# A change to a kernel

A Trainium2 kernel in raw Bass. Each change is traced through the code before it is run; then its result is given, and at the end why.

## The inputs

From the reference program:

~~~python
D_MODEL = 2048
BATCH = 1
SEQ = 256
DEPTH = 1
DEC_BATCH = 8
DEC_SEQ = 8
PAST_LEN = 256
PAGE_SIZE = 128
N_HEADS = 16
HEAD_DIM = D_MODEL // N_HEADS
KV_HEADS = 4
Q_PER_KV = N_HEADS // KV_HEADS
IDX_HEADS = 16
IDX_DIM = 64
TOPK_MAX = 256
Q_BLOCK = 64
N_BUCKETS = 32
MAX_DISTANCE = 128
HG_EXPAND = 128
HG_HEADS = D_MODEL // HG_EXPAND
HG_DK = HG_EXPAND
HG_DV = D_MODEL // HG_HEADS
HG_CHUNK = 32
MEM_LEN = 256
X_HEADS = 4
X_HEAD_DIM = D_MODEL // X_HEADS
D_FF = 11 * D_MODEL // 4
CONV_W = 3
EPS = 1e-6
A_WIDTH = N_HEADS * HEAD_DIM
KV_WIDTH = KV_HEADS * HEAD_DIM
B_WIDTH = HG_HEADS * HG_DV
HG_KWIDTH = HG_HEADS * HG_DK
MERGE_WIDTH = A_WIDTH
MIX_SIZES = (A_WIDTH, KV_WIDTH, KV_WIDTH, IDX_HEADS * IDX_DIM, IDX_HEADS, IDX_DIM,
             HG_KWIDTH, HG_KWIDTH, B_WIDTH, B_WIDTH, MERGE_WIDTH, MERGE_WIDTH)
MIX_WIDTH = sum(MIX_SIZES)
kernel_name = 'hybrid_dsa_hgrn2_memxattn_convffn_step'
~~~

The reference program's inputs, by name, type and shape:

~~~text
x_prompt: float32 [1, 256, 2048]
x_sample: float32 [8, 8, 2048]
mem_prompt: float32 [1, 256, 2048]
cache_k: float32 [1, 20, 128, 4, 128]
cache_v: float32 [1, 20, 128, 4, 128]
cache_idx_k: float32 [1, 20, 128, 64]
cache_mem_k: float32 [1, 8, 256, 4, 512]
cache_mem_v: float32 [1, 8, 256, 4, 512]
state_hgrn: float32 [1, 8, 16, 128, 128]
state_conv: float32 [1, 8, 2, 5632]
page_table: int32 [8, 2]
rel_bias: float32 [32, 16]
hg_lb: float32 [2, 2048]
g_pre_mix: float32 [1, 2048]
w_in: float32 [1, 2048, 16464]
hg_norm: float32 [1, 2048]
w_out: float32 [1, 2048, 2048]
g_post_mix: float32 [1, 2048]
g_pre_x: float32 [1, 2048]
g_mem: float32 [1, 2048]
w_xq: float32 [1, 2048, 2048]
w_xk: float32 [1, 2048, 2048]
w_xv: float32 [1, 2048, 2048]
w_xo: float32 [1, 2048, 2048]
g_post_x: float32 [1, 2048]
g_pre_ffn: float32 [1, 2048]
w_up: float32 [1, 2048, 11264]
conv_w: float32 [1, 3, 5632]
conv_b: float32 [1, 5632]
w_down: float32 [1, 5632, 2048]
g_post_ffn: float32 [1, 2048]
~~~

## The kernel

This version passes the check below. Parts that the changes do not touch are left out, as marked.

~~~python
import math
from contextlib import ExitStack
import numpy as np
import concourse.bass as bass
from concourse import mybir
FP32 = mybir.dt.float32
FP32R = mybir.dt.float32r
I32 = mybir.dt.int32
ALU = mybir.AluOpType
ACT = mybir.ActivationFunctionType
AX = mybir.AxisListType
P = 128
D = 2048
KD = D // P
SEQ = 256
DB, DT = 8, 8
NS = DB * DT
T = SEQ + NS
MEM = 256
PAGE = 128
NPG = 2
PAST = PAGE * NPG
POOL = 20
KVH, QPK, H = 4, 4, 16
IDX = 64
L_S = PAST + DT
TOPK_P, TOPK_S = 64, 66
PAD_S = -TOPK_S % 8
NB, NHG = 32, 16
XH, XD = 4, 4
FF = 5632
FT = FF // P
LV = 7
LVS = 3
R = 4
DOWN_K = FT // R
ARENA = 53184 - R * KD * P - KD * T
EPS = 1e-6
NEG = -1e30
O_Q, O_K, O_V, O_IQ, O_IW, O_IK = 0, 2048, 2560, 3072, 4096, 4112
O_HQ, O_HF, O_HI, O_HG, O_GA, O_GB = 4176, 6224, 8272, 10320, 12368, 14416
DIST0 = PAST + DT - 1
NDIST = 392
PAR_ROWS = (P, 120, 88)
PAR_DMAS = 14
BIAS_DMAS = 1 + 2 * H
HEAD_STEPS = 41
def parameter_rows(A):
    vec = [(0, 16 * i, A[n]) for i, n in enumerate(("g_pre_mix", "hg_norm", "g_post_mix", "g_pre_x", "g_mem",
                                                    "g_post_x", "g_pre_ffn", "g_post_ffn"))]
    vec += [(1, 0, A["hg_lb"][0:1]), (1, 16, A["hg_lb"][1:2]), (1, 32, A["conv_b"]), (1, 76, A["conv_w"][0, 0:1]),
            (2, 0, A["conv_w"][0, 1:2]), (2, 44, A["conv_w"][0, 2:3])]
    return [(g, r, v.rearrange("o (k p) -> (o k) p", p=P)) for g, r, v in vec]
CONST = {}
_at = 0
for _name, _cols in (("ident", 128), ("ones", 128), ("level", 8 * 128), ("level_s", 4 * 64), ("causal", 512),
                     ("causal_new", 8), ("other_seq", 64), ("dist", NDIST), ("heads_of", 128),
                     ("w_place", 512), ("spread", 1024), ("scan_keep", T), ("seq_of", 8)):
    CONST[_name] = (_at, _cols)
    _at += _cols
NCONST = _at
def shape_constants():
    c = np.zeros((P, NCONST), np.float32)
    def put(name, a):
        o, n = CONST[name]
        a = np.asarray(a, np.float32).reshape(a.shape[0], n)
        c[:a.shape[0], o:o + n] = a
# ... lines 68 to 99 left out
class Steps:
    def __init__(self, eng, sem):
        self.eng, self.sem, self.base, self.n = eng, sem, 0, 0
    def did(self, ins):
        ins.then_inc(self.sem, 1)
        self.n += 1
    def sync(self):
        self.eng.wait_ge(self.sem, self.base + self.n)
    def then(self, ins):
        self.did(ins)
        self.sync()
    def enter(self, it, per):
        self.start, self.per = self.base + self.n, per
        self.base, self.n = self.start + it * per, 0
    def leave(self, count):
        assert self.n == self.per, (self.n, self.per)
        self.base, self.n = self.start + count * self.per, 0
def hybrid_layer(nc, A, O, const_dram):
    ctx = ExitStack()
    with ctx:
        def sem(name):
            return ctx.enter_context(nc.semaphore(name))
        ds = bass.ds
        ring_at = -(-nc.sbuf_base // 64) * 64
        ring = ctx.enter_context(nc.sbuf_tensor("ring", [P, R, KD, P], FP32))[:]
        h_at = ring_at + 4 * R * KD * P
        hT = ctx.enter_context(nc.sbuf_tensor("h", [P, KD, T], FP32))[:]
        arena_at = h_at + 4 * KD * T
        arena = ctx.enter_context(nc.sbuf_tensor("arena", [P, ARENA], FP32))
        pages = ctx.enter_context(nc.sbuf_tensor("pages", [1, DB * NPG], I32))
        psum = ctx.enter_context(nc.psum_tensor("psum", [P, 8 * 512], FP32))
        bias_dram = nc.dram_tensor("bias_by_distance", (H, P, NDIST), FP32, kind="Internal").ap()
        top = [0]
        def take(*shape):
            n = int(np.prod(shape))
            a = arena[:, top[0]:top[0] + n]
            top[0] += n
            assert top[0] <= ARENA
            if len(shape) == 2:
                a = a.rearrange("p (a b) -> p a b", a=shape[0])
            elif len(shape) == 3:
                a = a.rearrange("p (a b c) -> p a b c", a=shape[0], b=shape[1])
            return a
        def alias(name, offset, *shape):
            return nc.alloc_sbuf_tensor_at(name, [P] + list(shape), FP32R, offset=offset)[:]
        h_lo = alias("h_low", h_at, KD, T)
        w_lo = alias("w_low", ring_at, R, KD, P)
        SPLIT_AT = ARENA - KD * T - 2 * KD * P
        x_hi = alias("x_high", arena_at + 4 * SPLIT_AT, KD, T)
        w_hi = alias("w_high", arena_at + 4 * (SPLIT_AT + KD * T), 2, KD, P)
        def bank(i, n=1):
            return psum[:, 512 * i:512 * (i + n)]
        consts = take(NCONST)
        def const(name, rows=P):
            o, n = CONST[name]
            return consts[0:rows, o:o + n]
        ident, ones = const("ident"), const("ones")
# ... lines 157 to 170 left out
        BASE = top[0]
        G_PRE_MIX, G_HG, G_POST_MIX, G_PRE_X, G_MEM, G_POST_X, G_PRE_FFN, G_POST_FFN = \
# ... lines 173 to 175 left out
        MIX = top[0]
# ... lines 177 to 206 left out
        TA = top[0]
# ... lines 208 to 213 left out
        M_HI = SPLIT_AT + KD * (T - MEM)
# ... lines 215 to 235 left out
        f_k = take(T)
# ... lines 237 to 251 left out
        gate = take(3, T)
# ... lines 253 to 261 left out
        f_e = take(T)
# ... lines 263 to 298 left out
        pcf = take(2, 4)
        x_out = conv_rows
        assert top[0] <= SPLIT_AT
        top[0] = BASE
        y_rows = take(3, D)
        S = {n: sem(n) for n in """
            x_loaded mem_loaded const_loaded par_loaded pages_loaded wik_loaded ikpage_loaded rel_loaded
            slab_used bank_free act_step dve_step pool_step small_set
            sumsq_done var_ready seed_ready diag_ready par_T par_evac lb_max lb_exp
            row_T x_evac h_evac m_evac
            ik_mm ik_evac idx_zero iw_T iw_evac idx_mm idx_free page_T page_evac dup_ready iqs_ready
            sidx_mm sidx_relu sidx_sum selected out_T out_evac out_sent memo_sent
            bias_mm bias_evac bias_stored bias_loaded
            q_staged v_staged bm_ready s_mm s_read s_max s_exp s_prob p_T p_evac pv_mm o_evac
            kv_loaded0 kv_loaded1 kt_T kt_evac b_staged
            f_ready logf_ready d_ready e_ready qk_ready a_mm aT_ready ke_T keN_ready s1_mm s1_ready st_mm
            vm_ready o_mm osq_ready ss_mm v_ready r_seed st_ready state_sent head_done pcol_ready
            sold_loaded0 sold_loaded1
            n_sum n_mm n_var n_seed n_t n_x n_sq n_h slab_hi slab_lo in_hi in_lo h_low v_T v_evac m_high m_low mem_T mem_copied y_high y_low
            kx_loaded0 kx_loaded1 kx_T kx_edve kx_eact kx_used sx_evac sx_T sx_max sx_exp sx_prob sx_pT sx_pevac
            px_max px_exp px_prob px_T px_evac vx_mm vx_evac
            conv_loaded conv_T conv_evac ctx_ready c_ready g_ready y_done cn_T cn_evac xo_T xo_edve xo_eact final_sent
            """.split()}
        N = type("Semaphores", (), S)
        slab_ready = [sem(f"slab{j}_ready") for j in range(R)]
        kv_loaded = [N.kv_loaded0, N.kv_loaded1]
        sold_loaded = [N.sold_loaded0, N.sold_loaded1]
        kx_loaded = [N.kx_loaded0, N.kx_loaded1]
        w_in = A["w_in"][0].rearrange("(k p) n -> p k n", p=P)
        B_IQ, B_K, B_V, B_QQ, B_MEM = 0, 8, 12, 16, 32
        B_HG = 64
        B_OUT = B_HG + 6 * NHG
        B_XQ, B_XO = B_OUT + KD, B_OUT + 2 * KD
        B_UP = B_XO + KD
        B_DOWN = B_UP + 2 * FT
        B_END = B_DOWN + R * KD
        IN_HG, IN_OUT = 0, 4
        IN_XQ = IN_OUT + 4
        IN_XO = IN_XQ + KD
        IN_UP = IN_XO + 4
        FREE = 2
        ATT_S = float(P) ** -0.5
        X_S = float(512) ** -0.5
        TOK = [(0, P), (P, P), (SEQ, NS)]
# ... lines 343 to 358 left out
        def two_back(it, per, g):
            return it * per + max(g - 1, 0)
        block = ctx.enter_context(nc.Block())
        @block.sync
        def _(sp):
# ... lines 364 to 366 left out
            def slab(s, j, src):
                sp.wait_ge(N.slab_used, s - (R - 1))
                sp.dma_start(ring[:, j], src).then_inc(slab_ready[j], 16)
            def stretch(s0, tiles, w, col):
                with sp.Fori(0, tiles // R) as it:
                    for j in range(R):
                        slab(it * R + s0 + j, j, w[:, :, ds(it * (R * P) + col + j * P, P)])
# ... lines 374 to 383 left out
            with sp.Fori(0, NHG // 2) as it:
                for e in range(2):
                    for g, col in enumerate((O_HF, O_HQ, O_HI, O_HG, O_GA, O_GB)):
                        n = 6 * e + g
                        slab(it * 12 + B_HG + n, n % R, w_in[:, :, ds(it * (2 * P) + col + e * P, P)])
                        if g == 4:
                            sp.wait_ge(N.head_done, two_back(it, 2, e))
                            sp.dma_start(s_old[:, e], hg_in[ds(it * 2 + e, 1)].rearrange("o c b v -> (o c) b v"))\
                              .then_inc(sold_loaded[e], 16)
            stretch(B_OUT, 16, A["w_out"][0].rearrange("(k p) n -> p k n", p=P), 0)
            sp.wait_ge(N.head_done, NHG)
            sp.wait_ge(N.state_sent, 32 * NHG)
            for n in range(2):
# ... lines 397 to 441 left out
        def _(pe):
            mm, tr = nc.tensor.matmul, nc.tensor.transpose
            def project(s0, tiles, rhs, n=T):
                with pe.Fori(0, tiles // R) as it:
                    for j in range(R):
                        pe.wait_ge(slab_ready[j], it * 16 + 16 * (s0 // R + 1))
                        pe.wait_ge(N.bank_free, it * R + s0 + j + FREE - 1)
                        for k in range(KD):
                            last = mm(bank(j % 2)[:, 0:n], ring[:, j, k, :], rhs[:, k, :], start=k == 0, stop=k == KD - 1)
                        last.then_inc(N.slab_used, 1)
            def three_products(j, n, lo, split, count):
                out = bank(j % 2)[:, 0:T]
                pe.wait_ge(N.slab_hi, n)
                for k in range(KD):
                    mm(out, w_hi[:, j % 2, k, :], x_hi[:, k, :], start=k == 0, stop=False)
                pe.wait_ge(N.slab_lo, n)
                for k in range(KD):
                    mm(out, w_lo[:, j, k, :], x_hi[:, k, :], start=False, stop=False)
                pe.wait_ge(split, count)
                for k in range(KD):
                    last = mm(out, w_hi[:, j % 2, k, :], lo[:, k, :], start=False, stop=k == KD - 1)
                return last
            def project_split(s0, tiles, lo, split, count):
                with pe.Fori(0, tiles // R) as it:
                    for j in range(R):
                        pe.wait_ge(N.bank_free, it * R + s0 + j + FREE - 1)
                        three_products(j, it * R + s0 - B_MEM + j + 1, lo, split, count).then_inc(N.slab_used, 1)
            def project_rows(s_ready, j, free, xx, tiles):
                pe.wait_ge(slab_ready[j], s_ready)
                pe.wait_ge(N.bank_free, free)
                for m, (t0, rows) in enumerate(tiles):
                    for k in range(KD):
                        last = mm(bank(j % 2)[0:rows, m * P:(m + 1) * P], xx[:, k, t0:t0 + rows], ring[:, j, k, :],
                                  start=k == 0, stop=k == KD - 1)
                last.then_inc(N.slab_used, 1)
# ... lines 477 to 535 left out
            def sample_scores(b):
                if b >= 2:
                    pe.wait_ge(N.sidx_relu, b - 1)
                mm(bank(6 + b % 2)[:, 0:L_S], iq_s[:, b], ik_all[:, b], start=True, stop=True).then_inc(N.sidx_mm, 1)
            def sample_sum(b):
                pe.wait_ge(N.sidx_relu, b + 1)
                mm(bank(2)[0:NS, 0:L_S], w_sel[:, b], relu_s[:, b % 2], start=b == 0, stop=b == DB - 1)\
                    .then_inc(N.sidx_sum, 1)
# ... lines 544 to 558 left out
            def memory_tile(it, i):
                n, j, out = it * R + i, i % R, bank(i % 2)[:, 0:MEM]
                pe.wait_ge(N.bank_free, it * R + i + B_MEM + FREE - 1)
                pe.wait_ge(N.slab_hi, n + 1)
                for k in range(KD):
                    mm(out, w_hi[:, j % 2, k, :], m_hi[:, k, :], start=k == 0, stop=False)
                pe.wait_ge(N.slab_lo, n + 1)
                for k in range(KD):
                    mm(out, w_lo[:, j, k, :], m_hi[:, k, :], start=False, stop=False)
                for k in range(KD):
                    last = mm(out, w_hi[:, j % 2, k, :], m_lo[:, k, :], start=False, stop=k == KD - 1)
                last.then_inc(N.slab_used, 1)
            def memory_T(it, i):
                pe.wait_ge(N.bank_free, it * R + i + B_MEM + FREE + 1)
                pe.wait_ge(N.mem_copied, it * R + max(i - 1, 0))
                for m in range(2):
                    last = tr(bank(2 + i % 2)[:, m * P:(m + 1) * P], mf[:, i % 2, m * P:(m + 1) * P], ident)
                last.then_inc(N.mem_T, 1)
# ... lines 577 to 586 left out
            def scores(it, g):
                pe.wait_ge(N.s_read, two_back(it, QPK, g))
                b = bank(2 + g % 2)
                mm(b[:, 0:P], qs[:, g, 0:P], kT[:, ds(it, 1), 0:P].rearrange("p o k -> p (o k)"), start=True, stop=True)
                mm(b[:, P:3 * P], qs[:, g, P:SEQ], kT[:, ds(it, 1), 0:SEQ].rearrange("p o k -> p (o k)"),
                   start=True, stop=True).then_inc(N.s_mm, 1)
            def weigh(it, g):
                pe.wait_ge(N.s_prob, it * QPK + g + 1)
                pe.wait_ge(N.p_evac, two_back(it, QPK, g))
                b = bank(4 + g % 2)
                for i, (src) in enumerate((0, P, 2 * P)):
                    last = tr(b[:, i * P:(i + 1) * P], prob[:, g % 2, src:src + P], ident)
                last.then_inc(N.p_T, 1)
                pe.wait_ge(N.p_evac, it * QPK + g + 1)
                pe.wait_ge(N.o_evac, two_back(it, QPK, g))
                o = bank(6 + g % 2)
                mm(o[:, 0:SEQ], vs[:, 0], probT[:, g % 2, 0:SEQ], start=True, stop=False)
                mm(o[:, P:SEQ], vs[:, 1], probT[:, g % 2, SEQ:384], start=False, stop=True).then_inc(N.pv_mm, 1)
# ... lines 605 to 653 left out
            def head(it, e):
                k1 = it * 2 + e + 1
                def tile(g):
                    n = 6 * e + g
                    pe.wait_ge(N.bank_free, it * 12 + B_HG + n + FREE - 1)
                    return n % R, it * 12 + B_HG - B_MEM + n + 1
                def project_one(g):
                    three_products(*tile(g), h_lo, N.in_lo, 4).then_inc(N.slab_used, 1)
                project_one(0)
                project_one(1)
                project_one(2)
                project_one(3)
                pe.wait_ge(N.head_done, it * 2 + e)
                pe.wait_ge(N.bank_free, it * 12 + B_HG + 6 * e + 3 + FREE)
                for m, (t0, rows) in enumerate(TOK):
                    last = tr(bank(7)[0:rows, m * P:(m + 1) * P], vf[:, t0:t0 + rows], ident)
                last.then_inc(N.v_T, 1)
                project_one(4)
                pe.wait_ge(N.qk_ready, k1)
                for b in range(2):
                    c = slice(b * P, (b + 1) * P)
                    for l in range(LV + 1):
                        kk, qq = (lev[:, l, c], levq[:, l, c]) if l < LV else (f_k[:, c], hq[:, c])
                        last = mm(bank(2 + 2 * b + l // 4)[:, (l % 4) * P:(l % 4 + 1) * P], kk, qq, start=True, stop=True)
                    last.then_inc(N.a_mm, 1)
                for l in range(LVS + 1):
                    kk, qq = (lev[:, l, SEQ:T], levq[:, l, SEQ:T]) if l < LVS else (f_k[:, SEQ:T], hq[:, SEQ:T])
                    last = mm(bank(6)[0:NS, l * NS:(l + 1) * NS], kk, qq, start=True, stop=True)
                last.then_inc(N.a_mm, 1)
                pe.wait_ge(N.v_evac, k1)
                for m, (t0, rows) in enumerate(TOK):
                    last = tr(bank(7)[0:rows, m * P:(m + 1) * P], ke[:, t0:t0 + rows], ident)
                last.then_inc(N.ke_T, 1)
                project_one(5)
                pe.wait_ge(N.keN_ready, k1)
                pe.wait_ge(N.aT_ready, k1)
                mm(bank(4)[:, 0:P], keN[:, 0], vh[:, 0], start=True, stop=True).then_inc(N.s1_mm, 1)
                mm(bank(5)[:, 0:P], keN[:, 1], vh[:, 1], start=True, stop=True)
                pe.wait_ge(N.vm_ready, k1)
                for i in range(2):
                    last = mm(bank(2 + i)[:, 0:512], keN[0:NS, 2], v_m[0:NS, 4 * i:4 * i + 4, :], start=True, stop=True)
                last.then_inc(N.st_mm, 1)
                o = bank(6)
                mm(o[:, 0:P], vh[:, 0], a_T[:, 0], start=True, stop=True)
                mm(o[:, P:SEQ], vh[:, 1], a_T[:, 1], start=True, stop=False)
                pe.wait_ge(N.s1_ready, k1)
                mm(o[:, P:SEQ], s1, qb[:, P:SEQ], start=False, stop=True)
                mm(o[:, SEQ:T], vh[0:NS, 2], a_T[0:NS, 2, 0:NS], start=True, stop=False, skip_group_check=True)
                pe.wait_ge(sold_loaded[e], it * 16 + 16)
                for b in range(DB):
                    c = slice(SEQ + b * DT, SEQ + (b + 1) * DT)
                    last = mm(o[:, c], s_old[:, e, b], qb[:, c], start=False, stop=b == DB - 1, skip_group_check=True)
                last.then_inc(N.o_mm, 1)
                pe.wait_ge(N.osq_ready, k1)
                mm(bank(7)[:, 0:T], ones, osq, start=True, stop=True).then_inc(N.ss_mm, 1)
            pe.wait_ge(N.in_hi, IN_OUT)
            with pe.Fori(0, NHG // 2) as it:
                head(it, 0)
                head(it, 1)
            def norm_sums(i, pre):
                pe.wait_ge(N.n_sum, i + 1)
                mm(bank(2)[:, 0:T], ones, sqacc, start=True, stop=True).then_inc(N.n_mm, 1)
                if pre:
                    for f in range(KD):
                        pe.wait_ge(N.n_sq, i * KD + f + 1)
                        last = mm(bank(3)[:, 0:T], ones, sqbuf[:, f % 2], start=f == 0, stop=f == KD - 1)
                        last.then_inc(N.n_mm, 1)
            pe.wait_ge(N.head_done, NHG)
            pe.wait_ge(N.in_hi, IN_XQ)
            project_split(B_OUT, 16, zq_lo, N.in_lo, 8)
            norm_sums(0, True)
            pe.wait_ge(N.in_hi, IN_XO)
            project_split(B_XQ, 16, h_lo, N.h_low, KD)
            pe.wait_ge(N.bank_free, B_XQ + KD + FREE)
            def chunk_T(c, e):
                for dt in range(XD):
                    last = tr(bank(2 + c % 2)[:, dt * P:(dt + 1) * P],
                              kx[:, e, c % 2, (c // 2) * 512 + dt * P:(c // 2) * 512 + (dt + 1) * P], ident)
                last.then_inc(N.kx_T, 1)
            def chunk_evac_wait(half, c):
                pe.wait_ge(N.kx_eact if c % 2 else N.kx_edve, half + c // 2 + 1)
            def sample_chunk(it, e, c):
                chunk_evac_wait((it * 2 + e) * 4, c)
                x, mt = c // 2, c % 2
                for dt in range(XD):
                    last = mm(bank(0)[:, ds(it * 64 + mt * 256 + e * 32 + x * 8, 8)], kxT[:, mt, dt],
                              qx[:, 4 * x + dt, ds(it * 16 + SEQ + e * DT, DT)], start=dt == 0, stop=dt == XD - 1)
                if c == 7:
                    last.then_inc(N.kx_used, 1)
# ... lines 743 to 750 left out
            def prompt_chunk(c):
                chunk_evac_wait(32, c)
                x, mt = c // 2, c % 2
                for qt in range(2):
                    for dt in range(XD):
                        last = mm(bank(4 + 2 * qt + x // 2)[:, (x % 2) * 256 + mt * P:(x % 2) * 256 + (mt + 1) * P],
                                  qx[:, 4 * x + dt, qt * P:(qt + 1) * P], kxT[:, mt, dt], start=dt == 0, stop=dt == XD - 1)
                if c == 7:
                    last.then_inc(N.kx_used, 1)
# ... lines 760 to 817 left out
            with pe.Fori(0, KD // 2) as it:
                for e in range(2):
                    pe.wait_ge(N.bank_free, it * 2 + B_DOWN + e + FREE - 1)
                    pe.wait_ge(slab_ready[0], it * 32 + 16 * (B_DOWN // R + e + 1))
                    for k in range(DOWN_K):
# ... lines 823 to 853 left out
        def _(dve):
            V = nc.vector
            st = Steps(dve, N.dve_step)
            def refine(r, v, tmp):
                st.then(V.tensor_tensor(tmp, r, r, ALU.mult))
                st.then(V.tensor_tensor(tmp, tmp, v, ALU.mult))
                st.then(V.tensor_scalar(tmp, tmp, -0.5, 1.5, ALU.mult, ALU.add))
                return V.tensor_tensor(r, r, tmp, ALU.mult)
# ... lines 862 to 896 left out
            dve.wait_ge(N.idx_zero, 2)
            dve.wait_ge(N.bank_free, 8 + FREE)
            for par_, off in ((0, 0), (1, 64)):
                rows = slice(off, off + 64)
# ... lines 901 to 923 left out
            def top(w, rounds, rows):
                for _ in range(rounds):
                    st.then(V.max(best[0:rows], w))
                    st.then(V.match_replace(w, best[0:rows], w, -3e38))
# ... lines 928 to 950 left out
            def slab_low(n, j):
                dve.wait_ge(N.slab_hi, n - B_MEM + 1)
                V.tensor_tensor(w_lo[:, j], ring[:, j], w_hi[:, j % 2].bitcast(FP32), ALU.subtract).then_inc(N.slab_lo, 1)
# ... lines 954 to 964 left out
            def logits(it, g):
                dve.wait_ge(N.s_mm, it * QPK + g + 1)
                dve.wait_ge(N.bm_ready, it * 8 + 2 * g + 2)
                V.scalar_tensor_tensor(logit[:, g % 2], bank(2 + g % 2)[:, 0:384], ATT_S, bm[:, g % 2], ALU.mult, ALU.add)\
                    .then_inc(N.s_read, 1)
                dve.wait_ge(N.s_read, it * QPK + g + 1)
                st.did(V.tensor_reduce(smx[:, g, 0:1], logit[:, g % 2, 0:P], AX.X, ALU.max, negate=True))
                V.tensor_reduce(smx[:, g, 1:2], logit[:, g % 2, P:384], AX.X, ALU.max, negate=True).then_inc(N.s_max, 1)
            def normalise(it, g):
                dve.wait_ge(N.s_exp, it * QPK + g + 1)
                st.then(V.reciprocal(smx[:, 4 + g, 2:4], smx[:, g, 2:4]))
                st.did(V.tensor_scalar(prob[:, g % 2, 0:P], prob[:, g % 2, 0:P], smx[:, 4 + g, 2:3], None, ALU.mult))
                V.tensor_scalar(prob[:, g % 2, P:384], prob[:, g % 2, P:384], smx[:, 4 + g, 3:4], None, ALU.mult)\
                    .then_inc(N.s_prob, 1)
# ... lines 979 to 1003 left out
            def input_low(src, lo, q0, n0):
                for q in range(4):
                    c = slice(4 * q, 4 * q + 4)
                    dve.wait_ge(N.in_hi, n0 + q + 1)
                    V.tensor_tensor(lo[:, c], src[:, c], x_hi[:, c].bitcast(FP32), ALU.subtract).then_inc(N.in_lo, 1)
            for j in range(2):
                slab_low(B_HG + j, j)
            input_low(hT, h_lo, 0, IN_HG)
            def bcast(a, n):
                return a.rearrange("p (o t) -> p o t", o=1).broadcast_to([P, n, a.shape[1]])
            def head(it, e, last_head=False):
                k1 = it * 2 + e + 1
                s0 = it * 12 + B_HG + 6 * e + FREE
                def low(g):
                    n = 6 * e + g + 2
                    slab_low(it * 12 + B_HG + n, n % R)
                dve.wait_ge(N.bank_free, s0 + 1)
                dve.wait_ge(N.pcol_ready, k1)
                st.then(V.tensor_scalar(f_e, f_e, 1.0, None, ALU.add))
                st.then(V.reciprocal(f_k, f_e))
                V.tensor_scalar(f_e, f_k, pcol[:, 1:2], pcol[:, 0:1], ALU.mult, ALU.add).then_inc(N.f_ready, 1)
                dve.wait_ge(N.f_ready, k1)
                st.did(V.tensor_scalar(f_k, f_e, -1.0, 1.0, ALU.mult, ALU.add))
                low(1)
                dve.wait_ge(N.logf_ready, k1)
                st.then(V.tensor_tensor_scan(f_b, const("scan_keep"), eb, 0.0, ALU.mult, ALU.add))
                for l in range(LV):
                    w, half = (T if l < LVS else SEQ), 2 ** l
                    segs = w // (2 * half)
                    b4 = f_b[:, 0:w].rearrange("p (s u h) -> p s u h", u=2, h=half)
                    d4 = lev[:, l, 0:w].rearrange("p (s u h) -> p s u h", u=2, h=half)
                    mid = b4[:, :, 0, half - 1:half].broadcast_to([P, segs, half])
                    st.did(V.tensor_tensor(d4[:, :, 0, :], mid, b4[:, :, 0, :], ALU.subtract))
                    st.did(V.tensor_tensor(d4[:, :, 1, :], b4[:, :, 1, :], mid, ALU.subtract))
                for c0, c1, w in ((0, SEQ, P), (SEQ, T, DT)):
# ... lines 1039 to 1041 left out
                    if c0 == 0:
                        st.did(last)
                last.then_inc(N.d_ready, 1)
                low(2)
                dve.wait_ge(N.e_ready, k1)
                dve.wait_ge(N.bank_free, s0 + 2)
                st.did(V.tensor_tensor(levq[:, 0:LVS], lev[:, 0:LVS], bcast(hq, LVS), ALU.mult))
# ... lines 1049 to 1051 left out
                st.did(V.tensor_tensor(ke, ke, f_k, ALU.mult))
                V.tensor_tensor(qb[:, P:T], eb[:, P:T], hq[:, P:T], ALU.mult).then_inc(N.qk_ready, 1)
                low(3)
                for b in range(3):
                    rows, nl, w = (P, LV + 1, P) if b < 2 else (NS, LVS + 1, NS)
                    src = (bank(2 + 2 * b, 2) if b < 2 else bank(6)[0:NS, 0:nl * NS]).rearrange("p (l t) -> p l t", l=nl)
                    am = a_m.rearrange("p l t -> p (l t)")[0:rows, 0:nl * w].rearrange("p (l t) -> p l t", l=nl)
                    dve.wait_ge(N.a_mm, it * 6 + 3 * e + b + 1)
                    st.then(V.tensor_tensor(am, src, level if b < 2 else level_s, ALU.mult))
                    last = V.tensor_reduce(a_T[0:rows, b, 0:w], am.rearrange("p l t -> p t l"), AX.X, ALU.add)
                    if b < 2:
                        st.then(last)
                last.then_inc(N.aT_ready, 1)
                low(4)
                dve.wait_ge(N.bank_free, s0 + 6)
                st.then(V.tensor_scalar(gate[:, 0:2], gate[:, 0:2], 1.0, None, ALU.add))
                st.then(V.scalar_tensor_tensor(gate[:, 1], gate[:, 2], 1.0, gate[:, 1], ALU.add, ALU.mult))
                st.then(V.reciprocal(gate[:, 0:2], gate[:, 0:2]))
                dve.wait_ge(N.st_mm, k1)
                dve.wait_ge(N.s1_ready, k1)
                dve.wait_ge(N.state_sent, it * 64 + 32 * e)
                dve.wait_ge(sold_loaded[e], it * 16 + 16)
                st.did(V.scalar_tensor_tensor(s2, s1, eb[:, SEQ - 1:SEQ], bank(5)[:, 0:P], ALU.mult, ALU.add))
                for b in range(DB):
                    at = SEQ + (b + 1) * DT
                    last = V.scalar_tensor_tensor(s_new[:, b], s_old[:, e, b], eb[:, at - 1:at],
                                                  bank(2 + b // 4)[:, (b % 4) * P:(b % 4 + 1) * P], ALU.mult, ALU.add)
                last.then_inc(N.st_ready, 1)
                low(5)
                dve.wait_ge(N.ss_mm, k1)
                V.tensor_scalar(osq, bank(7)[:, 0:T], 1.0 / P, EPS, ALU.mult, ALU.add).then_inc(N.v_ready, 1)
                dve.wait_ge(N.r_seed, k1)
                dve.wait_ge(N.v_ready, k1)
                st.then(refine(o_r, osq, ntmp))
                if not last_head:
                    low(6)
                st.then(V.tensor_tensor(o_n, bank(6)[:, 0:T], o_r, ALU.mult))
                st.then(V.scalar_tensor_tensor(o_n, o_n, pcol[:, 2:3], hgr, ALU.mult, ALU.mult))
                st.then(V.tensor_tensor(o_n, o_n, gate[:, 1], ALU.mult))
                st.then(V.tensor_tensor(gate[:, 0], gate[:, 0], zq[:, ds(it * 2 + e, 1)].rearrange("p o t -> p (o t)"), ALU.mult))
                V.tensor_tensor(zq[:, ds(it * 2 + e, 1)].rearrange("p o t -> p (o t)"), gate[:, 0], o_n, ALU.add)\
                    .then_inc(N.head_done, 1)
            slab_low(B_HG + 2, 2)
            with dve.Fori(0, NHG // 2 - 1) as it:
                st.enter(it, 2 * HEAD_STEPS)
                head(it, 0)
                head(it, 1)
            st.leave(NHG // 2 - 1)
            head(NHG // 2 - 1, 0)
            head(NHG // 2 - 1, 1, last_head=True)
            dve.wait_ge(N.head_done, NHG)
            def squares_split(s0):
                st.then(V.memset(sqacc, 0.0))
                def four(it):
                    for j in range(R):
                        y = hT[:, ds(it * R + j, 1)].rearrange("p o t -> p (o t)")
                        dve.wait_ge(N.bank_free, it * R + s0 + FREE + j + 1)
                        st.then(V.tensor_tensor(ntmp, y, y, ALU.mult))
                        st.then(V.tensor_tensor(sqacc, sqacc, ntmp, ALU.add))
                        slab_low(it * R + s0 + j + 2, (j + 2) % R)
# ... lines 1112 to 1138 left out
            def evac_even(it, e, n0):
                for c in range(0, 8, 2):
                    cc = n0 + c if it is None else it * 16 + 8 * e + c
                    dve.wait_ge(N.kx_T, cc + 1)
                    V.tensor_copy(kxT[:, 0].rearrange("p a b -> p (a b)"), bank(2)).then_inc(N.kx_edve, 1)
# ... lines 1144 to 1153 left out
            for qt in range(2):
                s3 = bank(4 + 2 * qt, 2).rearrange("p (x m) -> p x m", x=XH)
                st.then(V.tensor_reduce(smx2[:, qt, :], s3, AX.X, ALU.max, negate=True))
                V.tensor_scalar(smx2[:, 2 + qt, :], smx2[:, qt, :], X_S, None, ALU.mult).then_inc(N.px_max, 1)
            dve.wait_ge(N.sx_T, 1)
            s3 = bank(1).rearrange("p (r m) -> p r m", r=2)
            st.then(V.tensor_reduce(smx2[:, 6, 0:2], s3, AX.X, ALU.max, negate=True))
            V.tensor_scalar(smx2[:, 6, 2:4], smx2[:, 6, 0:2], X_S, None, ALU.mult).then_inc(N.sx_max, 1)
            for qt in range(2):
                dve.wait_ge(N.px_exp, 4 * qt + 4)
# ... lines 1164 to 1168 left out
            for rt in range(2):
                V.tensor_scalar(px[:, rt], px[:, rt], smx2[:, 6, rt:rt + 1], None, ALU.mult).then_inc(N.sx_prob, 1)
            for j in range(2):
                slab_low(B_XO + j, j)
# ... lines 1173 to 1181 left out
            def conv_gate(it, e, more):
# ... lines 1183 to 1185 left out
                dve.wait_ge(N.ctx_ready, it * 4 + 2 * e + 2)
                dve.wait_ge(N.bank_free, it * 4 + B_UP + 2 * e + 1 + FREE)
                ap = a_ext[:, e, 0:SEQ + 2]
                asm = a_ext[:, e, SEQ + 2:].rearrange("p (b t) -> p b t", t=DT + 2)
# ... lines 1190 to 1219 left out
            with dve.Fori(0, KD // 2) as it:
                st.enter(it, 4)
                for e in range(2):
# ... lines 1223 to 1226 left out
                    y = hT[:, ds(it * 2 + e, 1)].rearrange("p o t -> p (o t)")
                    dve.wait_ge(N.bank_free, it * 2 + B_DOWN + FREE + e + 1)
                    st.then(V.tensor_tensor(ntmp, y, y, ALU.mult))
                    st.then(V.tensor_tensor(sqacc, sqacc, ntmp, ALU.add))
# ... lines 1231 to 1239 left out
        def _(act):
            F = nc.scalar.activation
            st = Steps(act, N.act_step)
            act.dma_start(consts, const_dram).then_inc(N.const_loaded, 16)
            def met():
                act.wait_ge(N.const_loaded, 16)
# ... lines 1246 to 1257 left out
            st.then(F(small[:, 16:21], small[:, 8:13], ACT.Ln))
            F(small[:, 24:29], small[:, 16:21], ACT.Exp, scale=-0.5).then_inc(N.seed_ready, 1)
            act.wait_ge(N.lb_max, 1)
            F(sqbuf[:, 0, 16:48], sqbuf[:, 0, 16:48], ACT.Exp).then_inc(N.lb_exp, 1)
            act.wait_ge(N.par_evac, 1)
            for f in range(KD):
# ... lines 1264 to 1266 left out
                act.wait_ge(N.row_T, 3 * f + 2)
                F(hT[:, f], bank(2 + f % 2)[:, 0:T], ACT.Copy, scale=G_PRE_MIX[:, f:f + 1]).then_inc(N.h_evac, 1)
                act.wait_ge(N.row_T, 3 * f + 3)
                F(mT[:, f], bank(4 + f % 2)[:, 0:MEM], ACT.Copy, scale=G_MEM[:, f:f + 1]).then_inc(N.m_evac, 1)
            def evacuate(s0, tiles, dst, n=T):
                with act.Fori(0, tiles // 2) as it:
                    for e in range(2):
                        act.wait_ge(N.slab_used, it * 2 + s0 + e + 1)
                        met()
                        F(dst[:, ds(it * 2 + e, 1), 0:n].rearrange("p o t -> p (o t)"), bank(e)[:, 0:n], ACT.Copy)\
                            .then_inc(N.bank_free, 1)
# ... lines 1278 to 1283 left out
            act.wait_ge(N.ik_mm, 2)
            F(iwT[0:H], bank(3)[0:H, 0:T], ACT.Copy, scale=(IDX ** -0.5) * (H ** -0.5)).then_inc(N.ik_evac, 1)
            evacuate(B_K, 4, kT)
            for j in range(R):
# ... lines 1288 to 1307 left out
            def slab_high(j, ready):
                act.wait_ge(slab_ready[j], ready)
                F(w_hi[:, j % 2], ring[:, j], ACT.Copy).then_inc(N.slab_hi, 1)
            def first_highs(n):
                for j in range(2):
                    slab_high(j, 16 * (n // R + 1))
# ... lines 1314 to 1319 left out
            def memory_evac(it, i, more=True):
                act.wait_ge(N.slab_used, it * R + i + B_MEM + 1)
                F(mf[:, i % 2], bank(i % 2)[:, 0:MEM], ACT.Copy).then_inc(N.bank_free, 1)
                if more:
                    slab_high((i + 2) % R, it * 16 + 16 * ((B_MEM + i + 2) // R + 1))
            def memory_rows(it, i):
                act.wait_ge(N.mem_T, it * R + i + 1)
                F(mem_out[:, :, i * P:(i + 1) * P], bank(2 + i % 2)[:, 0:2 * P].rearrange("p (m c) -> p m c", m=2), ACT.Copy)\
                    .then_inc(N.mem_copied, 1)
            def send(it, dst, col):
                act.wait_ge(N.mem_copied, it * R + R)
                act.dma_start(dst[:, :, ds(col, 512)], mem_out).then_inc(N.memo_sent, 16)
# ... lines 1332 to 1349 left out
            def exps(it, g):
                act.wait_ge(N.s_max, it * QPK + g + 1)
                act.wait_ge(N.p_T, two_back(it, QPK, g))
                F(prob[:, g % 2, 0:P], logit[:, g % 2, 0:P], ACT.Exp, bias=smx[:, g, 0:1], accum_out=smx[:, g, 2:3])
                F(prob[:, g % 2, P:384], logit[:, g % 2, P:384], ACT.Exp, bias=smx[:, g, 1:2],
                  accum_out=smx[:, g, 3:4]).then_inc(N.s_exp, 1)
            def copies(it, g):
                act.wait_ge(N.p_T, it * QPK + g + 1)
                F(probT[:, g % 2], bank(4 + g % 2)[:, 0:384], ACT.Copy).then_inc(N.p_evac, 1)
                met()
                act.wait_ge(N.pv_mm, it * QPK + g + 1)
                F(zq[:, ds(it * QPK + g, 1), 0:SEQ].rearrange("p o t -> p (o t)"), bank(6 + g % 2)[:, 0:SEQ], ACT.Copy)\
                    .then_inc(N.o_evac, 1)
# ... lines 1363 to 1394 left out
                def four(it, last):
                    for j in range(R):
                        n = s0 + j + 2
                        act.wait_ge(N.slab_used, it * R + s0 + j + 1)
                        met()
                        F(dst[:, ds(it * R + j, 1), 0:T].rearrange("p o t -> p (o t)"), bank(j % 2)[:, 0:T], ACT.Copy)\
                            .then_inc(N.bank_free, 1)
                        if j < 2 or not last:
                            slab_high(n % R, it * 16 + 16 * (n // R + 1))
# ... lines 1404 to 1407 left out
            def input_high(src, heads=0):
                for q in range(4):
                    if heads:
                        act.wait_ge(N.head_done, heads * (q + 1))
                    F(x_hi[:, 4 * q:4 * q + 4], src[:, 4 * q:4 * q + 4], ACT.Copy).then_inc(N.in_hi, 1)
            act.wait_ge(N.o_evac, H + DB)
            first_highs(B_HG)
            input_high(hT)
            def head(it, e):
                k1 = it * 2 + e + 1
                s0 = it * 12 + B_HG + 6 * e
                def high(g):
                    n = B_HG + 6 * e + g + 2
                    slab_high(n % R, it * 48 + 16 * (n // R + 1))
                def b(g):
                    return bank((6 * e + g) % 2)
                act.wait_ge(N.slab_used, s0 + 1)
                F(f_e, b(0)[:, 0:T], ACT.Exp, scale=-1.0).then_inc(N.bank_free, 1)
                high(0)
                act.wait_ge(N.slab_used, s0 + 2)
                F(hq, b(1)[:, 0:T], ACT.Copy).then_inc(N.bank_free, 1)
                high(1)
                act.wait_ge(N.f_ready, k1)
                F(eb, f_e, ACT.Ln).then_inc(N.logf_ready, 1)
                act.wait_ge(N.slab_used, s0 + 3)
                act.wait_ge(N.head_done, it * 2 + e)
                F(vf, b(2)[:, 0:T], ACT.Copy).then_inc(N.bank_free, 1)
                high(2)
                act.wait_ge(N.d_ready, k1)
                st.did(F(lev[:, 0:LVS], lev[:, 0:LVS], ACT.Exp))
                st.did(F(lev[:, LVS:LV, 0:SEQ], lev[:, LVS:LV, 0:SEQ], ACT.Exp))
                st.did(F(ke, ke, ACT.Exp))
                F(eb, f_b, ACT.Exp).then_inc(N.e_ready, 1)
                act.wait_ge(N.slab_used, s0 + 4)
                st.did(F(hgr, b(3)[:, 0:T], ACT.Copy))
                F(gate[:, 2], b(3)[:, 0:T], ACT.Exp, scale=-1.0).then_inc(N.bank_free, 1)
                act.wait_ge(N.v_T, k1)
                st.did(F(vh[:, 0:2], bank(7)[:, 0:2 * P].rearrange("p (m c) -> p m c", m=2), ACT.Copy))
                F(vh[0:NS, 2], bank(7)[0:NS, 2 * P:3 * P], ACT.Copy).then_inc(N.v_evac, 1)
                high(3)
                act.wait_ge(N.slab_used, s0 + 5)
                F(gate[:, 0], b(4)[:, 0:T], ACT.Exp, scale=-1.0).then_inc(N.bank_free, 1)
                high(4)
                act.wait_ge(N.ke_T, k1)
                st.did(F(keN[:, 0:2], bank(7)[:, 0:2 * P].rearrange("p (m c) -> p m c", m=2), ACT.Copy))
                F(keN[0:NS, 2], bank(7)[0:NS, 2 * P:3 * P], ACT.Copy).then_inc(N.keN_ready, 1)
                act.wait_ge(N.slab_used, s0 + 6)
                F(gate[:, 1], b(5)[:, 0:T], ACT.Exp, scale=-1.0).then_inc(N.bank_free, 1)
                high(5)
                act.wait_ge(N.s1_mm, k1)
                F(s1, bank(4)[:, 0:P], ACT.Copy).then_inc(N.s1_ready, 1)
                act.wait_ge(N.o_mm, k1)
                F(osq, bank(6)[:, 0:T], ACT.Square).then_inc(N.osq_ready, 1)
                act.wait_ge(N.v_ready, k1)
                st.then(F(o_r, osq, ACT.Ln))
                F(o_r, o_r, ACT.Exp, scale=-0.5).then_inc(N.r_seed, 1)
            with act.Fori(0, NHG // 2) as it:
                st.enter(it, 2 * 7)
                head(it, 0)
                head(it, 1)
            st.leave(NHG // 2)
            def seed(nv):
                act.wait_ge(N.n_var, nv)
                st.then(F(rstd, var, ACT.Ln))
                F(rstd, rstd, ACT.Exp, scale=-0.5).then_inc(N.n_seed, 1)
            def norm(i, nv, mmv, pre):
                seed(nv)
                if pre:
                    for f in range(KD):
                        act.wait_ge(N.n_x, i * KD + f + 1)
                        if f >= 2:
                            act.wait_ge(N.n_mm, mmv + f - 1)
                        F(sqbuf[:, f % 2], xT[:, f], ACT.Square).then_inc(N.n_sq, 1)
                    seed(nv + 1)
                    for f in range(KD):
                        act.wait_ge(N.n_h, i * KD + f + 1)
                        F(x_hi[:, f], hT[:, f], ACT.Copy).then_inc(N.in_hi, 1)
# ... lines 1485 to 1491 left out
            def evac_odd(it, e, n0):
                for c in range(1, 8, 2):
                    cc = n0 + c if it is None else it * 16 + 8 * e + c
                    act.wait_ge(N.kx_T, cc + 1)
                    F(kxT[:, 1].rearrange("p a b -> p (a b)"), bank(3), ACT.Copy).then_inc(N.kx_eact, 1)
# ... lines 1497 to 1502 left out
            for qt in range(2):
                act.wait_ge(N.px_max, qt + 1)
                for x in range(XH):
                    F(pp[:, qt, x], bank(4 + 2 * qt + x // 2)[:, (x % 2) * MEM:(x % 2 + 1) * MEM], ACT.Exp,
                      bias=smx2[:, 2 + qt, x:x + 1], scale=X_S, accum_out=smx2[:, 4 + qt, x:x + 1]).then_inc(N.px_exp, 1)
            act.wait_ge(N.sx_max, 1)
            for rt in range(2):
# ... lines 1510 to 1531 left out
            def conv_input(it, e, more):
# ... lines 1533 to 1546 left out
                act.wait_ge(N.c_ready, it * 2 + e + 1)
                act.wait_ge(N.bank_free, s0 + 2 + FREE)
                F(gl[:, e], cv[:, e], ACT.Gelu_apprx_tanh).then_inc(N.g_ready, 1)
            with act.Fori(0, FT // 2 - 1) as it:
# ... lines 1551 to 1554 left out
            def down_high(it, e, j):
                act.wait_ge(slab_ready[j], it * 32 + 16 * (B_DOWN // R + e + 1))
                act.wait_ge(N.slab_used, it * 8 + B_DOWN + 4 * e + (-1, 0, 2)[j - 1])
                F(wd_hi[:, (3 * e + j) % 2], ring[:, j, 0:DOWN_K], ACT.Copy).then_inc(N.slab_hi, 1)
# ... lines 1559 to 1580 left out
        def _(pool):
            G = nc.gpsimd
# ... lines 1583 to 1595 left out
            pool.wait_ge(N.out_evac, 5)
            pool.wait_ge(N.bank_free, B_QQ + FREE)
            for dst, src in ((new_k, key_out[:, 0:2]), (new_ks, key_out[0:NS, 2]), (new_v, vN[:, 0:2]),
                             (new_vs, vN[0:NS, 2]), (new_ik, ik_out[:, 0:2]), (new_iks, ik_out[0:NS, 2])):
# ... lines 1600 to 1605 left out
            def table(offset, ap):
                return bass.AP(tensor=bias_dram.tensor, offset=offset, ap=ap)
# ... lines 1608 to 1616 left out
            def page_loads(pool_it, e, first):
                for pg in range(NPG):
                    at = pool_it * 4 + (2 * e + pg) if not first else 2 * e + pg
                    src = pages[0:1, ds(at, 1)] if not first else pages[0:1, at:at + 1]
                    page = pool.value_load(src, min_val=0, max_val=POOL - 1)
                    for buf, cache in ((k_page, "cache_k"), (v_page, "cache_v")):
                        pool.dma_start(buf[:, e, pg, :], A[cache][0][ds(page, 1)].rearrange("o s h d -> (o s) (h d)"))\
                            .then_inc(kv_loaded[e], 16)
            def bias_and_mask(it):
                for g in range(QPK):
                    pool.wait_ge(N.s_read, two_back(it, QPK, g))
                    hrow = toep[:, ds(it * QPK + g, 1), :].rearrange("p o k -> p (o k)")
                    G.tensor_tensor(bm[:, g % 2, 0:P], hrow[:, P:SEQ], sel_p[:, 0, 0:P], ALU.add).then_inc(N.bm_ready, 1)
                    G.tensor_tensor(bm[:, g % 2, P:384], hrow, sel_p[:, 1, :], ALU.add).then_inc(N.bm_ready, 1)
# ... lines 1631 to 1640 left out
            with pool.Fori(0, NHG // 2) as it:
                for e in range(2):
                    k1 = it * 2 + e + 1
                    pool.wait_ge(N.head_done, it * 2 + e)
                    pool.wait_ge(N.o_evac, H + DB)
                    G.tensor_copy(pcol, head_par[:, ds(it * 2 + e, 1), :].rearrange("p o c -> p (o c)"))\
                        .then_inc(N.pcol_ready, 1)
                    pool.wait_ge(N.v_evac, k1)
                    G.tensor_tensor(v_m[0:NS], vh[0:NS, 2].rearrange("p (o v) -> p o v", o=1).broadcast_to([NS, DB, P]),
                                    const("seq_of", NS).rearrange("p (b o) -> p b o", o=1).broadcast_to([NS, DB, P]),
                                    ALU.mult).then_inc(N.vm_ready, 1)
                    pool.wait_ge(N.st_ready, k1)
                    pool.dma_start(hg_out_p[ds(it * 2 + e, 1)].rearrange("o c v -> (o c) v"), s2).then_inc(N.state_sent, 16)
                    pool.dma_start(hg_out_s[ds(it * 2 + e, 1)].rearrange("o c b v -> (o c) b v"), s_new)\
                        .then_inc(N.state_sent, 16)
            def h_low(n0):
                for f in range(KD):
                    pool.wait_ge(N.in_hi, n0 + f + 1)
                    G.tensor_tensor(h_lo[:, f], hT[:, f], x_hi[:, f].bitcast(FP32), ALU.subtract).then_inc(N.h_low, 1)
            def add_residual(i):
                for f in range(KD):
                    pool.wait_ge(N.n_t, i * KD + f + 1)
                    G.tensor_tensor(xT[:, f], xT[:, f], hT[:, f], ALU.add).then_inc(N.n_x, 1)
# ... lines 1664 to 1679 left out
OUT_SHAPES = {
# ... lines 1681 to 1687 left out
def kernel(**inputs):
# ... lines 1689 to 1692 left out
    for name, a in list(inputs.items()) + [("shape_constants", shape_constants())]:
        a = np.ascontiguousarray(a)
        arrays["in_" + name] = a
        A[name] = nc.dram_tensor("in_" + name, a.shape, mybir.dt.from_np(a.dtype), kind="ExternalInput").ap()
    O = {n: nc.dram_tensor("out_" + n, s, FP32, kind="ExternalOutput").ap() for n, s in OUT_SHAPES.items()}
# ... lines 1698 to 1701 left out
~~~

## The check

Each version is built for the chip and then run in the instruction-level simulator with its race detector on. The run must end, and the outputs must be finite and agree with the reference within bounds. A version can fail by a data race, a semaphore race, a deadlock, NaN or inf, wrong values, a read of memory that it has not written, or a refusal by the build. The simulator fills memory that was never written with NaN and refuses most reads of bytes that still belong to an earlier tile.

## Change 1, to the kernel above

~~~diff
--- before.py
+++ after.py
@@ -44,7 +44,7 @@
 PAR_ROWS = (P, 120, 88)
 PAR_DMAS = 14
 BIAS_DMAS = 1 + 2 * H
-HEAD_STEPS = 41
+HEAD_STEPS = 36
 def parameter_rows(A):
     vec = [(0, 16 * i, A[n]) for i, n in enumerate(("g_pre_mix", "hg_norm", "g_post_mix", "g_pre_x", "g_mem",
                                                     "g_post_x", "g_pre_ffn", "g_post_ffn"))]
@@ -311,7 +311,7 @@
             bias_mm bias_evac bias_stored bias_loaded
             q_staged v_staged bm_ready s_mm s_read s_max s_exp s_prob p_T p_evac pv_mm o_evac
             kv_loaded0 kv_loaded1 kt_T kt_evac b_staged
-            f_ready logf_ready d_ready e_ready qk_ready a_mm aT_ready ke_T keN_ready s1_mm s1_ready st_mm
+            f_gate gate_log gate_sum gate_ready f_ready logf_ready d_ready e_ready qk_ready a_mm aT_ready ke_T keN_ready s1_mm s1_ready st_mm
             vm_ready o_mm osq_ready ss_mm v_ready r_seed st_ready state_sent head_done pcol_ready
             sold_loaded0 sold_loaded1
             n_sum n_mm n_var n_seed n_t n_x n_sq n_h slab_hi slab_lo in_hi in_lo h_low v_T v_evac m_high m_low mem_T mem_copied y_high y_low
@@ -1019,8 +1019,7 @@
                     slab_low(it * 12 + B_HG + n, n % R)
                 dve.wait_ge(N.bank_free, s0 + 1)
                 dve.wait_ge(N.pcol_ready, k1)
-                st.then(V.tensor_scalar(f_e, f_e, 1.0, None, ALU.add))
-                st.then(V.reciprocal(f_k, f_e))
+                dve.wait_ge(N.f_gate, k1)
                 V.tensor_scalar(f_e, f_k, pcol[:, 1:2], pcol[:, 0:1], ALU.mult, ALU.add).then_inc(N.f_ready, 1)
                 dve.wait_ge(N.f_ready, k1)
                 st.did(V.tensor_scalar(f_k, f_e, -1.0, 1.0, ALU.mult, ALU.add))
@@ -1064,9 +1063,8 @@
                 last.then_inc(N.aT_ready, 1)
                 low(4)
                 dve.wait_ge(N.bank_free, s0 + 6)
-                st.then(V.tensor_scalar(gate[:, 0:2], gate[:, 0:2], 1.0, None, ALU.add))
-                st.then(V.scalar_tensor_tensor(gate[:, 1], gate[:, 2], 1.0, gate[:, 1], ALU.add, ALU.mult))
-                st.then(V.reciprocal(gate[:, 0:2], gate[:, 0:2]))
+                dve.wait_ge(N.gate_log, k1)
+                V.tensor_tensor(gate[:, 1], gate[:, 1], gate[:, 2], ALU.add).then_inc(N.gate_sum, 1)
                 dve.wait_ge(N.st_mm, k1)
                 dve.wait_ge(N.s1_ready, k1)
                 dve.wait_ge(N.state_sent, it * 64 + 32 * e)
@@ -1087,6 +1085,7 @@
                     low(6)
                 st.then(V.tensor_tensor(o_n, bank(6)[:, 0:T], o_r, ALU.mult))
                 st.then(V.scalar_tensor_tensor(o_n, o_n, pcol[:, 2:3], hgr, ALU.mult, ALU.mult))
+                dve.wait_ge(N.gate_ready, k1)
                 st.then(V.tensor_tensor(o_n, o_n, gate[:, 1], ALU.mult))
                 st.then(V.tensor_tensor(gate[:, 0], gate[:, 0], zq[:, ds(it * 2 + e, 1)].rearrange("p o t -> p (o t)"), ALU.mult))
                 V.tensor_tensor(zq[:, ds(it * 2 + e, 1)].rearrange("p o t -> p (o t)"), gate[:, 0], o_n, ALU.add)\
@@ -1423,6 +1422,9 @@
                     return bank((6 * e + g) % 2)
                 act.wait_ge(N.slab_used, s0 + 1)
                 F(f_e, b(0)[:, 0:T], ACT.Exp, scale=-1.0).then_inc(N.bank_free, 1)
+                act.wait_ge(N.bank_free, s0 + FREE + 1)
+                st.then(F(f_e, f_e, ACT.Ln, bias=ones[:, 0:1]))
+                F(f_k, f_e, ACT.Exp, scale=-1.0).then_inc(N.f_gate, 1)
                 high(0)
                 act.wait_ge(N.slab_used, s0 + 2)
                 F(hq, b(1)[:, 0:T], ACT.Copy).then_inc(N.bank_free, 1)
@@ -1453,16 +1455,21 @@
                 F(keN[0:NS, 2], bank(7)[0:NS, 2 * P:3 * P], ACT.Copy).then_inc(N.keN_ready, 1)
                 act.wait_ge(N.slab_used, s0 + 6)
                 F(gate[:, 1], b(5)[:, 0:T], ACT.Exp, scale=-1.0).then_inc(N.bank_free, 1)
+                act.wait_ge(N.bank_free, s0 + FREE + 6)
+                F(gate, gate, ACT.Ln, bias=ones[:, 0:1]).then_inc(N.gate_log, 1)
                 high(5)
                 act.wait_ge(N.s1_mm, k1)
                 F(s1, bank(4)[:, 0:P], ACT.Copy).then_inc(N.s1_ready, 1)
                 act.wait_ge(N.o_mm, k1)
                 F(osq, bank(6)[:, 0:T], ACT.Square).then_inc(N.osq_ready, 1)
+                act.wait_ge(N.gate_sum, k1)
+                F(gate[:, 0:2], gate[:, 0:2], ACT.Exp, scale=-1.0).then_inc(N.gate_ready, 1)
                 act.wait_ge(N.v_ready, k1)
                 st.then(F(o_r, osq, ACT.Ln))
                 F(o_r, o_r, ACT.Exp, scale=-0.5).then_inc(N.r_seed, 1)
+            act.preload_act_table_set("natural_log_exp_and_others")
             with act.Fori(0, NHG // 2) as it:
-                st.enter(it, 2 * 7)
+                st.enter(it, 2 * 8)
                 head(it, 0)
                 head(it, 1)
             st.leave(NHG // 2)
~~~

### Trace

1. The diff in order.
 - `HEAD_STEPS` goes from 41 to 36.
 - Four semaphores are added: `f_gate gate_log gate_sum gate_ready`.
 - DVE head top: two `st.then` on `f_e`/`f_k` are replaced by a wait on `f_gate`.
 - DVE gate section: three `st.then` are replaced by a wait on `gate_log` and one add that increments `gate_sum`.
 - DVE head end: a wait on `gate_ready` is added.
 - ACT head top: `Ln` in place on `f_e`, then `Exp` into `f_k`.
 - ACT after tile 5: `Ln` in place over all of `gate`. After `osq`: `Exp` over `gate[:, 0:2]`.
 - ACT before the loop: `preload_act_table_set`. `st.enter` goes from `2 * 7` to `2 * 8`.

2. DVE step count. The diff removes 2 + 3 = 5 counted steps. The replacement add uses a plain `then_inc`, and 41 - 5 = 36. `leave` checks `self.n == self.per`, and `enter` gets `2 * HEAD_STEPS` = 72 for two heads. The last two heads run after `leave(7)`, which sets base to start + 7*72, so their waits count on from there. The count agrees.

3. ACT step count. The old head has three in the level section, then `hgr`, `vh`, `keN` and `o_r`, which is 7. The new `st.then(F(f_e, f_e, ACT.Ln, ...))` makes 8, so 16 per trip matches `2 * 8`.

4. Semaphore budget. Adding up the printed list gives 144 names, plus four `slab{j}_ready`, plus four new ones, for 152. The Trainium skill's overview gives 256 per NeuronCore.

5. Is the new `bank_free` wait on ACT reachable and exact? Tile n's evacuation brings `bank_free` to n + 1 + FREE. For head 0, s0 = 64: the Exp into `f_e` brings it to 67, and the wait is `s0 + FREE + 1` = 67. After tile 5 it is 72, and the wait is `s0 + FREE + 6` = 72. For it = 3, e = 1, s0 = 64 + 36 + 6 = 106, giving 109 and 114. For the last head, s0 = 64 + 84 + 6 = 154, giving 157 and 162. In this phase ACT alone increments it, and its next increment comes later in its own stream, so no other increment can satisfy the wait. The waits give each in-place Ln a completed producer. For `gate` that includes `gate[:, 2]`, whose Exp incremented at tile 3.

6. `f_e` and `f_k` inside a head. `st.then` makes ACT wait for its Ln before Exp reads `f_e`. DVE's `V.tensor_scalar(f_e, f_k, ...)` follows `dve.wait_ge(N.f_gate, k1)`, and that increment fires on completion of the instruction that reads `f_e` and writes `f_k`. Then `f_ready` orders the rewrite of `f_k` to 1 - f. There is one increment per head, so k1 runs 1 to 16.

7. Does ACT overwrite `f_k` too early in the next head? Formerly the DVE reciprocal came after `pcol_ready`, so after the previous `head_done`. ACT now writes it without that wait. The old readers are PE's matmuls with `f_k[:, c]` and `f_k[:, SEQ:T]`, and on DVE `V.tensor_scalar(f_e, f_k, ...)` and the products with `f_k`, of which `ke * f_k` is the last. In the previous head DVE waits for all three `a_mm` increments and runs `st.then` syncs that cover the `ke` step. Only later does it issue `v_ready`, and ACT passes `act.wait_ge(N.v_ready, k1)` before leaving that head. These readers are therefore ordered before the new write.

8. First head: `f_k` lies in a reused arena region whose earlier tenants are among left-out lines. Formerly the write followed `pcol_ready`, which followed `pool.wait_ge(N.o_evac, H + DB)`. ACT has its own `act.wait_ge(N.o_evac, H + DB)` before `first_highs`, and it already writes `f_e` behind only that. What the old route carried besides is Pool's earlier program order. In the printed attention code, Pool's `bm` additions feed `logits`, then `s_max`, exps, `s_prob`, `pv_mm` and `o_evac`. The full overlay and the sample branch are not printed, so a small doubt stays.

9. `gate` across heads. Before writing any part of `gate`, ACT waits `head_done` at it*2 + e, after the previous head's readers. Within the head the chain is: Ln increments `gate_log`; DVE waits it, adds `gate[:, 2]` into `gate[:, 1]` and increments `gate_sum`; ACT waits that and runs Exp; `gate_ready` precedes both DVE readers. `gate[:, 0]`, passed from Ln to Exp on ACT, is ordered through `gate_log` and `gate_sum`.

10. Can the new waits form a cycle? ACT reaches `gate_log` needing `slab_used` s0 + 6. PE's tile 5 needs `slab_lo`, supplied by `low(3)`, which DVE runs before its gate section. DVE issues `gate_sum` after `low(4)`, which needs `high(4)`, earlier on ACT than the tile-5 Exp. At `gate_sum` ACT has already issued `s1_ready` and `osq_ready`, so PE's `ss_mm` is not held. `v_ready` needs `low(5)`, and `high(5)` precedes `s1_mm` on ACT. ACT's `gate_ready` precedes `r_seed`, which DVE waits for first. At the head top, Ln and Exp wait only on ACT's own work. No cycle appears.

11. Removed DVE syncs. The top pair could have covered outstanding steps of the previous head, but that head ends with `st.then` steps and `pcol_ready` follows `head_done`. After the gate section, `s2` and `s_new` do not touch `gate`, and the next `refine` syncs. No dependence is left bare.

12. Values. `f_k` becomes exp(-ln(1 + e^-x)), the sigmoid. `gate[:, 0]` becomes one sigmoid, and `gate[:, 1]` becomes exp(-(ln(1+e1) + ln(1+e2))) = 1/((1+e1)(1+e2)), the old product. The bias `ones[:, 0:1]` is a [128,1] operand; `ones` is summed with elsewhere and divided by P, so it holds 1.0. ACT has waited on `const_loaded` through `met()`. Ordinary inputs do not overflow e^-x. The Trainium skill's ScalarE page measures exp up to 165 ULP off, about 2e-5, a modest error beside the Ln and Exp already in this chain.

13. Operands. `gate` is a contiguous [P, 3, T] fp32 SBUF tile, and ACT reads and writes SBUF. No new PSUM access exists. The named set holds both exp and ln. How the builder treats `preload_act_table_set` is not visible in the printed lines; nothing there contradicts the call.

14. Weighing. The riskiest new access is ACT's write of `f_k` ahead of `pcol_ready`. Between heads it is closed by `act.wait_ge(N.v_ready, k1)` behind DVE's `a_mm` waits, and at the start by ACT's `o_evac` wait. What remains is the unprinted overlay and the preload call, neither of which gives a failure on the printed lines. The forecast is a pass.

Verdict before the run: it passes the check (chance of passing: 84 in 100).

### Result

The version passed the check. It also gave the right result on a Trainium2 chip.

## Why change 1 passed

A near version deadlocked:

~~~text
DeadlockException: Deadlock detected!
simulate(): machine quiescent with 43 timeline(s) still parked — deadlock:
  core 0 I-2623: parked on SemWait { wait: SyncWait { sync_type: semaphore, id: 202, ant_name: Some("slab_hi"), wait_mode: sem_ge_reg, wait_value: None, wait_reg: Some("PE_tmp_2620") }, receive_overhead_ns: 29 }
  core 0 I-2641: parked
~~~

From that version to this one:

~~~diff
--- before.py
+++ after.py
@@ -1425,5 +1425,4 @@
                 act.wait_ge(N.bank_free, s0 + FREE + 1)
                 st.then(F(f_e, f_e, ACT.Ln, bias=ones[:, 0:1]))
-                act.wait_ge(N.head_done, it * 2 + e)
                 F(f_k, f_e, ACT.Exp, scale=-1.0).then_inc(N.f_gate, 1)
                 high(0)
~~~

The easiest break is a cycle at the top of ACT's head, because DVE looks one head ahead. Before it increments `head_done`, DVE runs `low(6)`, whose slab is tile 2 of the next head. ACT makes that slab's high part in the next head's `high(0)`.

What keeps this right is that the waits added ahead of `high(0)` need nothing from DVE. ACT's own `f_e` Exp satisfies `act.wait_ge(N.bank_free, s0 + FREE + 1)`, and the sync in `st.then` waits only for ACT's own steps. ACT's `head_done` wait stands later, after `high(1)`.

The near version put `act.wait_ge(N.head_done, it * 2 + e)` ahead of `high(0)`. In the second head it needs `head_done` 1. DVE's `low(6)` in its first head, which comes before that increment, is slab 72 and needs `slab_hi` 72 - 32 + 1 = 41, but ACT has made only 40, for slabs 32 to 71. PE's `project_one(2)` in the second head also needs 41. This fits the message: I-2623 is parked on `slab_hi` through a PE register. The wait's value and what the other instructions are parked on are not printed, so that pairing is likely, not shown. The rule comes from the code.

Without that wait, `f_k` is still safe between heads: ACT passes `v_ready`, which DVE issues after its three `a_mm` waits.

The trace in hindsight. The forecast was right. Step 10 decided the deadlock question with "At the head top, Ln and Exp wait only on ACT's own work", and step 7 closed the early `f_k` write through `v_ready` and `a_mm`. Step 10 did not name the `low(6)` to `high(0)` link that makes the head top sensitive. The recount gives 36 DVE steps, 8 ACT steps, 152 semaphores, and waits of 67, 72, 109, 114, 157 and 162. Step 8 rested partly on the left-out overlay lines, and step 13 left open how the builder treats `preload_act_table_set`. The simulator pass settles both for the checker, and the correct chip result shows no harm there.

To carry over. When work moves to an engine that also feeds look-ahead steps of another engine, check for each wait at the loop top whether its producer first needs something this engine issues only after that wait.
